# A change to a kernel

A Trainium2 kernel in raw Bass. Each change is traced through the code before it is run; then its result is given, and at the end why.

## The inputs

From the reference program:

~~~python
D_MODEL = 1024
BATCH = 1
SEQ = 256
DEPTH = 1
HEAD_DIM = 64
FOX_HEADS = 8
NSA_HEADS = 8
NSA_GROUPS = 2
NSA_HPG = NSA_HEADS // NSA_GROUPS
BRANCH_WIDTH = 512
N_BRANCH = 2
N_NSA_BRANCH = 3
ROPE_DIM = HEAD_DIM // 4
ROPE_THETA = 500000.0
Q_BLOCK = 128
CMP_LEN = 32
CMP_STRIDE = 16
CMP_HIDDEN = 2 * HEAD_DIM
SLC_LEN = 64
SLC_TOP = 16
WINDOW = 512
FORGET_BIAS_INIT = 4.0
FORCED_SCORE = 1e9
NEG_INF = -1e30
PEER_HEADS = 8
N_KEYS = 128
N_EXPERTS = N_KEYS * N_KEYS
PEER_QDIM = 256
PEER_TOPK = 16
PEER_CHUNK = 128
RMS_EPS = 1e-6
KV_WIDTH = NSA_GROUPS * HEAD_DIM
IN_SPLITS = (BRANCH_WIDTH, BRANCH_WIDTH, BRANCH_WIDTH, FOX_HEADS, BRANCH_WIDTH,
             KV_WIDTH, KV_WIDTH, KV_WIDTH, KV_WIDTH, KV_WIDTH, KV_WIDTH,
             NSA_HEADS * N_NSA_BRANCH, N_BRANCH * D_MODEL)
D_IN = sum(IN_SPLITS)
DELTA_HEAD_DIM = 128
DELTA_WIDTH = D_MODEL // 2
N_DELTA_HEADS = DELTA_WIDTH // DELTA_HEAD_DIM
SHORT_CONV = 5
CHUNK = 64
POOL_WINDOWS = (2, 4, 8, 16)
def setup_inputs(seed=0):
    out = dict(first_inputs(seed))
    for name, value in second_inputs(seed + 1).items():
        if name != "x":
            out[name + "_2"] = value
    return out
def setup_inputs(seed=0):
    import zlib
    import numpy as np
    out = dict(_drawn_inputs(seed))
    spreads = {}
    factors = {'norm_mix': 4.918,
     'fox_f_bias': 16.986,
     'nsa_cmp_pos': 7.747,
     'norm_ffn': 17.191,
     'norm_mix_w_2': 3.113,
     'head_norm_w_2': 5.809,
     'pool_scale_2': 4.03,
     'norm_ffn_w_2': 4.252,
     'norm_final_w_2': 8.081}
    for name, (base, spread) in spreads.items():
        noise = np.random.default_rng([zlib.crc32(name.encode()), seed]).standard_normal(out[name].shape)
        drawn = base * np.exp(spread * noise) if base else spread * noise
        out[name] = __import__('jax').numpy.asarray(drawn.astype(out[name].dtype))
    for name, factor in factors.items():
        out[name] = (out[name] * factor).astype(out[name].dtype)
    return out
~~~

## The kernel

This version passes the check below. Parts that the changes do not touch are left out, as marked.

~~~python
import concourse.bass as bass
from concourse import mybir
from contextlib import ExitStack
F32 = mybir.dt.float32
F32R = mybir.dt.float32r
U32 = mybir.dt.uint32
ALU = mybir.AluOpType
ACT = mybir.ActivationFunctionType
AX = mybir.AxisListType
P = 128
D = 1024
KB = D // P
S = 256
NT = S // P
HW = 1024
PW = 2048
BANK = 512
DH = 64
# ... lines 19 to 21 left out
NKEYS = 128
NEXP, CAP = 16, 32
EPS = 1e-6
NEG = -1e30
SCALE = DH ** -0.5
RING1, RING2, RING3 = 8, 8, 16
class Link:
    def __init__(self, eng, sem, n=0):
        self.eng, self.sem, self.n = eng, sem, n
# ... lines 31 to 34 left out
class Carve:
    def __init__(self, tile):
        self.tile, self.at = tile, 0
    def __call__(self, *shape):
# ... lines 39 to 41 left out
        part = self.tile[:, self.at:self.at + n]
        self.at += n
# ... lines 44 to 47 left out
class Ring:
    def __init__(self, places, loaded, used):
        self.places, self.slots, self.loaded, self.used = places, len(places), loaded, used
    def piece(self, g):
        return self.places[g % self.slots]
    def issue(self, sync, g, src, turn=0):
        if g >= self.slots:
            sync.wait_ge(self.used, g - self.slots + 1 + turn * self.slots)
        sync.dma_start(self.piece(g), src).then_inc(self.loaded[g % self.slots], 16)
    def arrived(self, eng, g, turn=0):
        eng.wait_ge(self.loaded[g % self.slots], 16 * (g // self.slots + 1) + 16 * turn)
def build_kernel(nc, A, out):
    ctx = ExitStack()
    with ctx:
        def sb(stack, name, shape, dt=F32):
            return stack.enter_context(nc.sbuf_tensor(name, shape, dt))
        stage_sems = []
        def lasting_sem(name):
            return ctx.enter_context(nc.semaphore(name))
        def sem(name):
            stage_sems.append(nc.alloc_semaphore(name))
            return stage_sems[-1]
# ... lines 70 to 74 left out
        ident = sb(ctx, "ident", [P, P])
        h = sb(ctx, "h", [P, NT, D])
        gains = sb(ctx, "gains", [P, 4, KB])
        ss = sb(ctx, "ss", [P, 4])
        ps = ctx.enter_context(nc.psum_tensor("ps", [P, 8, BANK], F32))
        arena = sb(ctx, "arena", [P, NKEYS * S])
        hT = sb(ctx, "hT", [P, KB, S])
# ... lines 82 to 88 stand in the diff
        consts_loaded = sem("consts_loaded")
        chain_act, chain_dve = lasting_sem("chain_act"), lasting_sem("chain_dve")
        links = {}
        def link(eng, name, s):
            old = links.get(name)
            links[name] = Link(eng, s, old.n if old else 0)
            return links[name]
        class T:
            pass
        T.nc, T.A, T.ctx, T.sb, T.sem, T.link, T.ps = nc, A, ctx, sb, sem, link, ps
        T.chain_act, T.chain_dve = chain_act, chain_dve
        T.ident, T.h, T.gains, T.ss = ident, h, gains, ss
        T.out, T.arena = out, arena
        T.ring1_tile = ring1_tile
        T.ring1, T.ring2_sems, T.ring3_sems = ring1, ring2_sems, ring3_sems
        def stream1(g):
            return A["stream1"][g]
        T.stream1 = stream1
        def stream2(g):
            return A["stream2"][g]
        T.stream2 = stream2
        x_loaded = sem("x_loaded")
        with nc.Block() as block:
            @block.sync
            def _(sync):
                sync.dma_start(h[:, :, :], A["x"].rearrange("(t p) d -> p t d", p=P)).then_inc(x_loaded, 16)
                for g in range(RING1):
                    ring1.issue(sync, g, stream1(g))
            @block.scalar
            def _(act):
                act.dma_start(gains[:, :, :], A["gains"]).then_inc(consts_loaded, 16)
                act.dma_start(ident[:, :], A["ident"]).then_inc(consts_loaded, 16)
                act.wait_ge(consts_loaded, 32)
                nc.scalar.activation(ss[:, 3:4], ident[:, 0:1], ACT.Sqrt)
                act.wait_ge(x_loaded, 16)
        T.hT, T.conv_w, T.ab_w = hT, conv_w, ab_w
        T.ring2 = Ring([arena[:, i * PW:(i + 1) * PW] for i in range(RING2)], *ring2_sems)
        second = Carve(arena[:, RING2 * PW:])
        T.utok, T.pool_m, T.qkv = second(2, NT, 256), second(NT, 4, S), second(12, S)
        T.z = arena[:, 14 * PW:14 * PW + DHEADS * S].rearrange("p (h s) -> p h s", h=DHEADS)
        T.split_stack = ExitStack()
# ... lines 130 to 135 left out
def split_tiles(T, stack, name):
    r = lambda n, shape: stack.enter_context(T.nc.sbuf_tensor(f"{name}_{n}", [P, *shape], F32R))
    T.parts = r("h_parts", (2, KB, S))
    T.w_parts = r("w_parts", (2, 2, HW))
def front(T, name, gain, ring, g0, groups, small, refill, xs=None, late_gates=None):
    nc, ps, hT, h, ss = T.nc, T.ps, T.hT, T.h, T.ss
    sem = T.sem
# ... lines 143 to 147 left out
    per = 2 if ring is T.ring1 else 1
    n_split = sum(g[1] for g in groups if g[0] == "F")
# ... lines 150 to 154 left out
        for mode, pieces, dst, func in groups:
# ... lines 156 to 168 left out
    with nc.Block() as block:
# ... lines 170 to 173 left out
        def _(act):
# ... lines 175 to 185 left out
            for b in range(TB):
                act.wait_ge(bank_ready, b + 1)
                nc.scalar.activation(hT[:, 2 * b, :], ps[:, b, 0:S], ACT.Copy, scale=T.gains[:, gain, 2 * b:2 * b + 1]).then_inc(bank_free, 1)
                if n_split:
                    act.wait_ge(bank_free, b + 1)
                    act.wait_ge(right_out, b + 1)
                    nc.scalar.activation(T.parts[:, 0, 2 * b:2 * b + 2, :], hT[:, 2 * b:2 * b + 2, :], ACT.Copy).then_inc(h_high, 1)
# ... lines 193 to 212 left out
        def _(dve):
# ... lines 214 to 217 left out
            nc.vector.tensor_scalar(ss[:, 2:4], ss[:, 0:2], 1.0 / D, EPS, ALU.mult, ALU.add).then_inc(mean_done, 1)
# ... lines 219 to 231 left out
            if n_split:
                for b in range(TB):
# ... lines 234 to 238 left out
                    two = slice(2 * b, 2 * b + 2)
                    nc.vector.tensor_tensor(T.parts[:, 1, two, :], hT[:, two, :], T.parts[:, 0, two, :].bitcast(F32),
# ... lines 241 to 247 left out
        def _(pe):
            pe.wait_ge(scaled, NT)
            for b in range(TB):
                for kk in range(2):
                    for t in range(NT):
                        k = 2 * b + kk
                        last = nc.tensor.transpose(ps[:, TB * kk + b, t * P:(t + 1) * P],
                                                   xs[:, t, k * P:(k + 1) * P], T.ident[:, :])
                last.then_inc(bank_ready, 1)
            def body(group, p, n, i):
                mode, bank = group[0], n % 4
                pe.wait_ge(bank_free, i * 4 + (TB + n - 3))
                for half in range(2):
                    g = g0 + (2 * n + half if per == 2 else n)
                    if mode == "F":
# ... lines 263 to 265 left out
                        for k in range(KB):
                            if u == 0 and k % 2 == 0:
                                pe.wait_ge(h_low, k // 2 + 1)
                            for m, (w, x) in enumerate(((wh, 0), (wl, 0), (wh, 1))):
                                last = nc.tensor.matmul(ps[:, bank, half * S:(half + 1) * S], w[:, k, :], T.parts[:, x, k, :],
# ... lines 271 to 275 left out
                    if per == 2:
                        ring.arrived(pe, g, i)
                        w = raw(2 * n + half)
                        for t in range(NT):
                            at = t * S + half * P
                            for k in range(KB):
                                last = nc.tensor.matmul(ps[:, bank, at:at + P], hT[:, k, t * P:(t + 1) * P], w[:, k, :],
                                                        start=(k == 0), stop=(k == KB - 1))
                        last.then_inc(ring.used, 1)
                    else:
# ... lines 286 to 288 left out
                        for k in range(KB):
                            last = nc.tensor.matmul(ps[:, bank, half * S:(half + 1) * S], hT[:, k, half * P:(half + 1) * P],
                                                    w[:, k, :], start=(k == 0), stop=(k == KB - 1))
                        if half == 1:
                            last.then_inc(ring.used, 1)
            pieces_of(pe, body)
            small(pe, small_done)
# ... lines 296 to 303 stand in the diff
G_ATT = G_GATE[EARLY_GATES]
def mixer1(T):
    nc, A, ps, sem = T.nc, T.A, T.ps, T.sem
    stack = ExitStack()
    sb = lambda name, shape: T.sb(stack, name, shape)
    h, hT, ident, ring = T.h, T.hT, T.ident, T.ring1
# ... lines 310 to 319 stand in the diff
    pos = sb("pos", [P, 2, CMP_LEN])
# ... lines 321 to 327 stand in the diff
        for g in range(RING1, G_MIXED + RING1):
            ring.issue(sync, g, T.stream1(g))
            if g == RING1:
                for dst, name in loads:
                    sync.dma_start(dst, A[name]).then_inc(mix_consts, 16)
# ... lines 333 to 343 stand in the diff
    gate_parts = lambda u: [T.w_parts[:, u % 2, a, :].rearrange("p (k c) -> p k c", k=KB) for a in range(2)]
    def gate_split_high(act, u):
        ring.arrived(act, G_GATE[u])
        if u >= 2:
            act.wait_ge(gate_done, u - 1)
        nc.scalar.activation(gate_parts(u)[0], gate_raw(u), ACT.Copy).then_inc(gate_high, 1)
    def gate_split_low(pool, u):
        pool.wait_ge(gate_high, u + 1)
        high, low = gate_parts(u)
# ... lines 353 to 361 stand in the diff
    rtmp = carve(2, 2 * S)
    kb = carve(2, CMP_LEN, 32)
    hsum = carve(2, P)
    hid = sb("hid", [P, 2, 2, 16])
    kcmp = sb("kcmp", [P, 2, 16])
# ... lines 367 to 372 stand in the diff
        if u >= 2 and u % 2 == 0:
            pe.wait_ge(gate_kept, u // 2)
        pe.wait_ge(gate_low, u + 1)
        wh, wl = gate_parts(u)
        for k in range(KB):
            for m, (w, x) in enumerate(((wh, 0), (wl, 0), (wh, 1))):
                last = nc.tensor.matmul(ps[:, 7, (u % 2) * S:(u % 2 + 1) * S], w[:, k, :], T.parts[:, x, k, :],
# ... lines 380 to 383 left out
    def gate_keep(act, pair):
        act.wait_ge(gate_done, 2 * pair + 2)
        at = MERGE + 2 * pair
        nc.scalar.activation(proj[:, at:at + 2, :].rearrange("p b s -> p (b s)"), ps[:, 7, :], ACT.Copy).then_inc(gate_kept, 1)
    def gate_keep_late(dve, pair):
        dve.wait_ge(gate_done, 2 * pair + 2)
        at = MERGE + 2 * pair
        nc.vector.tensor_copy(proj[:, at:at + 2, :].rearrange("p b s -> p (b s)"), ps[:, 7, :]).then_inc(gate_kept, 1)
    with nc.Block() as block:
        @block.sync
        def _(sync):
            for g in range(G_MIXED + RING1, G_ATT + RING1):
                ring.issue(sync, g, T.stream1(g))
        @block.gpsimd
        def _(pool):
            for u in range(2, EARLY_GATES + 1):
                gate_split_low(pool, u)
        @block.tensor
# ... lines 402 to 411 stand in the diff
                w1 = ring.piece(G_CMP[i]).rearrange("p (l c) -> p l c", l=8)
                for ll in range(8):
                    for grp in range(2):
                        lo, at = DH * grp, 64 * grp + 32 * (ll % 2)
                        last = nc.tensor.matmul(ps[at:at + 32, 2 + j, 0:P], kb[lo:lo + DH, j, 8 * lh + ll, :],
                                                w1[lo:lo + DH, ll, :], start=(lh == 0 and ll < 2),
                                                stop=(lh == 3 and ll >= 6), tile_position=(lo, at))
# ... lines 419 to 424 stand in the diff
            compress(1)
# ... lines 426 to 437 stand in the diff
            for j in range(2):
                pe.wait_ge(hsum_ready, j + 1)
                for grp in range(2):
                    for par in range(2):
                        at = 64 * grp + 32 * par
                        last = nc.tensor.matmul(ps[:, 4 + j, 16 * grp:16 * grp + NCMP], hsum[:, j, :],
                                                ident[:, at:at + NCMP], start=(par == 0), stop=(par == 1))
# ... lines 445 to 447 left out
            for grp in range(2):
                nc.tensor.matmul(ps[:, 6, 16 * grp:16 * grp + NCMP], w2[:, 0, :], hid[:, 0, grp, 0:NCMP],
                                 start=True, stop=True)
            for grp in range(2):
                last = nc.tensor.matmul(ps[0:NCMP, 6, P + DH * grp:P + DH * (grp + 1)], hid[:, 1, grp, 0:NCMP],
                                        w2[:, 1, 0:DH], start=True, stop=True)
            last.then_inc(kc_ps, 1)
            gate_unit(pe, 4)
            pe.wait_ge(kc_sb, 1)
            nc.tensor.matmul(ps[:, 0, 0:32], rot[:, :], kc_raw[:, :, :].rearrange("p g n -> p (g n)"),
                             start=True, stop=True).then_inc(kcr_ps, 1)
            gate_unit(pe, 5)
# ... lines 460 to 467 stand in the diff
            nc.scalar.activation(ft[:, 2, :], ft[:, 2, :], ACT.Ln, bias=1.0).then_inc(fe_ready, 1)
            act.wait_ge(ring.used, G_CMP[3] + 1)
            nc.scalar.activation(hsum[:, 0, :], ps[:, 2, 0:P], ACT.Copy).then_inc(hsum_ready, 1)
            gate_keep(act, 0)
# ... lines 472 to 475 left out
            for j in range(2):
                act.wait_ge(hid_ps, j + 1)
                for grp in range(2):
                    nc.scalar.activation(hid[:, j, grp, 0:NCMP], ps[:, 4 + j, 16 * grp:16 * grp + NCMP], ACT.Gelu).then_inc(hid_ready, 1)
# ... lines 480 to 483 left out
        def _(dve):
            link = T.link(dve, "dve", T.chain_dve)
            nc.vector.memset(kb[:, :, :, NCMP:], 0.0).then_inc(kb_ready, 1)
            for j in range(2):
                tok = proj[:, KC + j, :].rearrange("p (a b) -> p a b", b=16)
                for lh in range(2):
                    nc.vector.tensor_tensor(
                        kb[:, j, 16 * lh:16 * (lh + 1), 0:NCMP],
                        tok[:, lh:lh + NCMP, :].rearrange("p n l -> p l n"),
                        pos[:, j, 16 * lh:16 * (lh + 1)].unsqueeze(2).broadcast_to([P, 16, NCMP]),
                        ALU.add).then_inc(kb_ready, 1)
            nc.vector.tensor_scalar(ft[:, 0, :], ps[:, 4, 0:S], fbias[:, 0:1], None, ALU.add).then_inc(fz_ready, 1)
            dve.wait_ge(fz_ready, 1)
            link(nc.vector.tensor_scalar(ft[:, 1, :], ft[:, 0, :], 0.0, None, ALU.min))
            link(nc.vector.memset(ones_row[:, :], 1.0))
# ... lines 499 to 505 stand in the diff
                nc.vector.tensor_tensor(tmp, ps[:, j % 2, :].rearrange("p (b s) -> p b s", b=2), sin,
# ... lines 507 to 512 stand in the diff
            link(nc.vector.tensor_tensor_scan(clog[:, 0, :], ones_row[:, :], ft[:, 3, :], 0.0, ALU.mult, ALU.add))
            nc.vector.tensor_scalar(clog[:, 1, :], clog[:, 0, :], -1.0, None, ALU.mult)
            dve.wait_ge(kc_ps, 1)
            nc.vector.tensor_copy(vcmp[0:NCMP, :, :], ps[0:NCMP, 6, P:2 * P].rearrange("p (g d) -> p g d", g=2))
# ... lines 517 to 523 left out
            link(nc.vector.tensor_tensor(kcmp[:, :, :], kcmp[:, :, :], kc_raw[:, :, :], ALU.add))
    attention(T, stack, proj, vtok, gates, clog, kcmp, vcmp, causal, mask_cmp, sel8,
              gate_split_high, gate_split_low, gate_unit, gate_keep, gate_keep_late)
FOX, CMP, SLC, WIN = range(4)
def attention(T, stack, proj, vtok, gates, clog, kcmp, vcmp, causal, mask_cmp, sel8,
              gate_split_high, gate_split_low, gate_unit, gate_keep, gate_keep_late):
    nc, A, ps, sem = T.nc, T.A, T.ps, T.sem
    ring = T.ring1
    yT = T.carve(2, 4, S)
    LB = 3
    lg = T.carve(LB, 4, S)
    stat = T.sb(stack, "stat", [P, LB, 4, 4])
    pT = T.carve(2, 4, 2, P)
# ... lines 537 to 542 left out
    def stages(*parts, also=None):
        for n in range(len(units) + len(parts) - 1):
            for lag, part in enumerate(parts):
# ... lines 546 to 550 left out
    with nc.Block() as block:
        @block.sync
        def _(sync):
            for g in range(G_ATT + RING1, G_BRANCH + RING1):
# ... lines 555 to 560 left out
        def _(pe):
            def gate(n):
                if n in late:
                    gate_unit(pe, late[n])
            def score(n):
# ... lines 566 to 569 left out
                rows = slice(t * P, (t + 1) * P)
                for hp in range(2):
                    pair = 2 * hg + hp
                    halves = [(par, slice(DH * par, DH * (par + 1)), 2 * pair + par, sc(n)[:, par, hp, 0:w]) for par in range(2)]
                    if kind == FOX:
                        for par, half, hd, dst in halves:
                            nc.tensor.matmul(dst, proj[half, FQ + pair, rows], proj[half, FK + pair, 0:w], start=True, stop=False)
# ... lines 577 to 585 left out
            def transposes(n):
# ... lines 587 to 591 left out
                for q in range(4):
                    for b in range(blocks):
                        cols = slice(0, NCMP) if kind == CMP else slice(b * P, (b + 1) * P)
                        rows = NCMP if kind == CMP else P
                        at = ps[0:rows, 4 + q // 2, (q % 2) * S + b * P:(q % 2) * S + (b + 1) * P]
# ... lines 597 to 620 left out
        def _(dve):
            link = T.link(dve, "dve", T.chain_dve)
            def mask_max(n):
# ... lines 624 to 633 left out
                nc.vector.tensor_tensor(quad(x), sc(n)[:, :, :, 0:w],
                                        m.unsqueeze(1).unsqueeze(1).broadcast_to([P, 2, 2, w]), ALU.add).then_inc(masked, 1)
# ... lines 636 to 658 left out
        def _(act):
# ... lines 660 to 681 left out
            def gate(n):
# ... lines 683 to 695 left out
    T.yT, T.proj = yT, proj
def merge_and_peer(T):
    nc, A, ps, sem, ring = T.nc, T.A, T.ps, T.sem, T.ring1
    h, hT, ident = T.h, T.hT, T.ident
    arena, yT, proj = T.arena, T.yT, T.proj
# ... lines 701 to 713 left out
    carve = Carve(arena)
# ... lines 715 to 731 left out
    late_ring = Ring([T.ring1_tile[:, i, :] for i in range(4)], [sem(f"wq_loaded{i}") for i in range(4)], sem("wq_used"))
# ... lines 733 to 752 left out
    uses, turn, before = {}, [], []
# ... lines 754 to 787 left out
    with nc.Block() as block:
        @block.sync
        def _(sync):
# ... lines 791 to 797 left out
            for u in range(4):
                sync.dma_start(first_wq[u // 2][:, u % 2, :, :].rearrange("p k c -> p (k c)"), T.stream1(G_WQ + u)).then_inc(wq_loaded, 16)
            sync.wait_ge(ring.used, G_OUT + 4)
# ... lines 801 to 818 left out
        def _(pool):
            for u in range(UNITS):
                pool.wait_ge(idx_ready, u + 1)
                for k in range(TOPK):
# ... lines 823 to 832 left out
                    elif place_of(n) >= AT_ONCE:
                        pool.wait_ge(ring.used, G_WQ)
# ... lines 835 to 838 left out
        def _(pe):
# ... lines 840 to 908 left out
            def scores(hd):
# ... lines 910 to 912 left out
                for t in range(NT):
                    for c in range(2):
                        at = (2 * t + c) * NKEYS
# ... lines 916 to 1002 left out
        def _(act):
            for c in range(4):
                for n in range(2):
                    nc.scalar.activation(gate_of(c, n), gate_of(c, n), ACT.Sigmoid).then_inc(gate_open, 1)
# ... lines 1007 to 1034 left out
            def parts_high(t):
                act.wait_ge(h_act, 4 * (t + 1))
                act.wait_ge(h_dve, 4 * (t + 1))
                nc.scalar.activation(T.parts[:, 0, :, tok(t)], hT[:, :, tok(t)], ACT.Copy).then_inc(h_high, 1)
# ... lines 1039 to 1062 left out
            def second_high(t):
                for b in range(2):
                    act.wait_ge((fin_act, fin_dve)[b], 4 * (t + 1))
                    four = slice(4 * b, 4 * b + 4)
                    nc.scalar.activation(T.parts[:, 0, four, tok(t)], hT[:, four, tok(t)], ACT.Copy).then_inc(fin_high, 1)
# ... lines 1068 to 1178 left out
        def _(dve):
            link = T.link(dve, "dve", T.chain_dve)
            for c in range(4):
                dve.wait_ge(gate_open, 2 * (c + 1))
                dve.wait_ge(ring.used, G_BRANCH + 2 * (c + 1))
# ... lines 1184 to 1188 left out
                nc.vector.tensor_tensor(merged[:, 2 * c:2 * c + 2, :].rearrange("p b s -> p (b s)"),
                                        mt[:, c % 2, 0, :], mt[:, c % 2, 1, :], ALU.add).then_inc(merge_ready, 1)
            def residual(t, b):
                if t == NT - 1:
                    dve.wait_ge(ring.used, G_OUT + 4 * (b + 1))
# ... lines 1194 to 1196 left out
                nc.vector.tensor_tensor(x, x, ps[:, 4 + 2 * t + b, :], ALU.add).then_inc(res_done, 1)
            def mean(t):
# ... lines 1199 to 1201 left out
                nc.vector.scalar_tensor_tensor(ssq[:, 6 + t:7 + t], ssq[:, 2 * t + 1:2 * t + 2], 1.0 / D, ssq[:, 4 + t:5 + t],
                                               ALU.mult, ALU.add).then_inc(mean_done, 1)
# ... lines 1204 to 1260 left out
            def experts_of(u):
# ... lines 1262 to 1266 left out
                nc.vector.scalar_tensor_tensor(idx[:, u % 3, :], i12[:, 0, :], float(NKEYS), i12[:, 1, :],
                                               ALU.mult, ALU.add).then_inc(idx_ready, 1)
            def dots(i):
                j, n0, size = groups[i]
                for n in range(n0, n0 + size):
                    u, k = n // TOPK, n % TOPK
                    dve.wait_ge(landed[place_of(n)], 16 * turn[n])
                    nc.vector.tensor_tensor_reduce(slot(n)[:, 0:D], slot(n)[:, 0:D], xrow(j // (QUADS // NT)), 1.0, 0.0,
                                                   ALU.mult, ALU.add, act_in[:, u % 2, k:k + 1]).then_inc(dot_done, 1)
# ... lines 1276 to 1339 left out
            for j in range(1, QUADS):
                for n, i in enumerate(of_quad(j)):
# ... lines 1342 to 1349 left out
                    if n == 0 and j == QUADS // NT + 1:
                        dve.wait_ge(slot_free, FIRST)
                        nc.vector.tensor_tensor(h[:, 0, :], h[:, 0, :], ps[:, 4:6, :].rearrange("p b d -> p (b d)"), ALU.add).then_inc(fin_h, 1)
# ... lines 1353 to 1356 left out
                    if n == 0 and j == QUADS // NT + 4:
# ... lines 1358 to 1361 left out
                        nc.vector.scalar_tensor_tensor(fss[:, 0, 5:6], fss[:, 0, 4:5], EPS, fss[:, 0, 2:3], ALU.mult, ALU.add).then_inc(fin_mean, 1)
# ... lines 1363 to 1375 left out
            for b in range(2):
# ... lines 1377 to 1381 left out
                nc.vector.tensor_tensor(h[:, 1, cols], h[:, 1, cols], ps[:, 6 + b, :], ALU.add).then_inc(fin_h, 1)
# ... lines 1383 to 1394 left out
            nc.vector.scalar_tensor_tensor(fss[:, 1, 5:6], fss[:, 1, 3:4], 1.0 / D, fss[:, 1, 2:3], ALU.mult, ALU.add).then_inc(fin_mean, 1)
# ... lines 1396 to 1435 left out
DHEADS, DK, CH = 4, 128, 64
NU = NT * 2 * DHEADS
# ... lines 1438 to 1441 left out
def second_block(T):
    nc, A, ps, sem = T.nc, T.A, T.ps, T.sem
    h, hT, ident = T.h, T.hT, T.ident
    ring = T.ring2
    high = T.arena[:, RING2 * PW:]
    T.expert_ring = ExpertRing(T.arena, *T.ring3_sems)
    stack = ExitStack()
    sb = lambda name, *shape: T.sb(stack, name, [P, *shape])
# ... lines 1450 to 1473 left out
    T.low = T.sb(stack, "low", [P, 4 * PW])
# ... lines 1475 to 1487 left out
    pool_ps, pool_sb, pool2_ps, g_in, g_exp, al_exp, a_in = (sem(f"pl_{n}") for n in ("ps", "sb", "ps2", "g_in", "g_exp", "al_exp", "a_in"))
    with nc.Block() as block:
# ... lines 1490 to 1494 left out
        def _(act):
# ... lines 1496 to 1501 left out
            nc.scalar.activation(beta, ab[:, :, :, 1, :], ACT.Sigmoid).then_inc(ab_in, 1)
# ... lines 1503 to 1531 left out
        def _(dve):
# ... lines 1533 to 1551 left out
            nc.vector.tensor_tensor(abr[:, 0, :, :, :], abr[:, 0, :, :, :], dtb, ALU.add).then_inc(g_in, 1)
# ... lines 1553 to 1560 left out
            for i in range(2):
                dve.wait_ge(ss_ps, i + 1)
                nc.vector.tensor_scalar(rs[:, eight(i)], ps[:, (7, 0)[i], eight(i)], EPS, None, ALU.add).then_inc(ss_sb, 1)
# ... lines 1564 to 1641 left out
def delta(T, stack, z, oT, masks, inc, inc_own, decay_mask, eye_own, same_chunk, ones, head_norm, tok2, qkT, beta, g_):
    nc, A, ps, sem = T.nc, T.A, T.ps, T.sem
    h, ident, ring = T.h, T.ident, T.ring2
# ... lines 1645 to 1648 left out
    at, qkm, x_, xT = (by_unit() for _ in range(4))
# ... lines 1650 to 1655 left out
    grp = lambda x, b: x[:, 4 * b:4 * b + 4, :]
# ... lines 1657 to 1666 left out
    with nc.Block() as block:
        @block.vector
        def _(dve):
# ... lines 1670 to 1681 left out
            for d in range(2):
# ... lines 1683 to 1686 left out
                nc.vector.scalar_tensor_tensor(rows, rows, 0.0, decay_mask[:, d, :].unsqueeze(1).broadcast_to([P, NT * DHEADS, CH]),
                                               ALU.min, ALU.add).then_inc(d2_in, 1)
# ... lines 1689 to 1758 left out
    with nc.Block() as block:
# ... lines 1760 to 1808 left out
        def _(act):
            for n in range(4, STEPS):
# ... lines 1811 to 1814 left out
                for u in range(2 * (n - 4), min(2 * (n - 4) + 2, 2 * NU)):
                    dst, by = ((kdec, scal[:, 2, :]), (kb_, scal[:, 3, :]))[u // NU]
# ... lines 1817 to 1819 left out
        def _(dve):
            eye = eye_own[:, :].unsqueeze(1).broadcast_to([P, 4, CH])
            for n in range(STEPS):
                lev, b = n // 4, n % 4
                if lev == 0:
                    dve.wait_ge(p_ps, n + 1)
                    nc.vector.tensor_tensor(own(x_, b), eye, bank_own(n % 2), ALU.subtract).then_inc(x_done, 1)
                    dve.wait_ge(alt_ready, n + 1)
                    nc.vector.tensor_tensor(own(xT, b), eye, alt(n), ALU.subtract).then_inc(x_done, 1)
# ... lines 1829 to 1852 left out
    with nc.Block() as block:
# ... lines 1854 to 1926 left out
        def _(dve):
            link = T.link(dve, "dve", T.chain_dve)
            for b in range(4):
                dve.wait_ge(wu_ps, 2 * b + 2)
                nc.vector.tensor_copy(grp(u_, b), bank4(3 * (b % 2) + 2)).then_inc(u_sb, 1)
            dve.wait_ge(u_sb, 4)
            def add_sides(st, d):
# ... lines 1934 to 1936 left out
                nc.vector.tensor_tensor(od[cols, 0, t, :, :], od[cols, 1 - d, t, :, :], bank4(4 + d)[cols], ALU.add).then_inc(o_sum, 1)
# ... lines 1938 to 1970 left out
            nc.vector.tensor_scalar(orn[:, :, :], orn[:, :, :], 1.0 / DK, EPS, ALU.mult, ALU.add).then_inc(on_ms, 1)
# ... lines 1972 to 1981 left out
        def _(act):
            for b in range(4):
                act.wait_ge(wu_ps, 2 * b + 1)
                both = ps[:, 3 * (b % 2):3 * (b % 2) + 2, 0:DHEADS * CH].rearrange("p a (h c) -> p h a c", h=DHEADS)
                nc.scalar.activation(grp(wT, b).rearrange("p h (a c) -> p h a c", a=2), both, ACT.Copy).then_inc(w_sb, 1)
# ... lines 1987 to 1999 left out
def experts(T, oT):
    nc, A, ps, sem = T.nc, T.A, T.ps, T.sem
    h, hT, ident, ring, ring2 = T.h, T.hT, T.ident, T.expert_ring, T.ring2
# ... lines 2003 to 2015 left out
    sb = lambda name, *shape: T.sb(stack, name, [P, *shape])
# ... lines 2017 to 2019 left out
    gate, place, place_f = T.sb(stack, "gate", [NEXP, CAP]), T.sb(stack, "place2", [NEXP, CAP], U32), T.sb(stack, "place_f", [NEXP, CAP])
# ... lines 2021 to 2046 left out
    with nc.Block() as block:
# ... lines 2048 to 2198 left out
        def _(act):
# ... lines 2200 to 2206 left out
            def keep_left(c):
                act.wait_ge(turned, 2 * c + 1)
                nc.scalar.activation(hT[:, 2 * c, :], ps[:, 4 + 2 * (c % 2), 0:S], ACT.Copy, scale=T.gains[:, 3, 2 * c:2 * c + 1]).then_inc(hT_act, 1)
# ... lines 2210 to 2251 left out
        def _(dve):
# ... lines 2253 to 2257 left out
            for c in range(4):
                dve.wait_ge(ring2.used, G2_OUT + c + 1)
                x = h[:, :, 256 * c:256 * (c + 1)]
                nc.vector.tensor_tensor(x, x, ps[:, c, :].rearrange("p (t c) -> p t c", t=NT), ALU.add).then_inc(res2, 1)
# ... lines 2262 to 2269 left out
            nc.vector.tensor_scalar(rms[:, 0, :], rms[:, 0, :], 1.0 / D, EPS, ALU.mult, ALU.add).then_inc(mean_in, 1)
# ... lines 2271 to 2291 left out
            nc.vector.tensor_tensor(diag[:, :, :], place_f[:, :].unsqueeze(1).broadcast_to([NEXP, NEXP, CAP]),
                                    ident[0:NEXP, 0:NEXP].unsqueeze(2).broadcast_to([NEXP, NEXP, CAP]), ALU.mult).then_inc(rep_ready, 1)
            nc.vector.tensor_copy(rep[:, 0, :, :], place_f[:, :].unsqueeze(1).broadcast_to([NEXP, 4, CAP]))
            nc.vector.tensor_copy(rep[:, 1, :, :], gate[:, :].unsqueeze(1).broadcast_to([NEXP, 4, CAP])).then_inc(rep_ready, 1)
# ... lines 2296 to 2314 left out
            for half in range(2):
                for t in range(NT):
                    cols_h = slice(half * BANK, (half + 1) * BANK)
                    dve.wait_ge(out_ps, 2 * half + t + 1)
                    nc.vector.tensor_tensor(h[:, t, cols_h], h[:, t, cols_h], ps[:, 2 * t + half, :], ALU.add).then_inc(h_ready, 1)
            dve.wait_ge(o_squares, 4)
            link(nc.vector.tensor_tensor(ss[:, 0:2], ssq[:, 0:2], ssq[:, 2:4], ALU.add))
            nc.vector.tensor_scalar(ss[:, 2:4], ss[:, 0:2], 1.0 / D, EPS, ALU.mult, ALU.add).then_inc(o_mean, 1)
# ... lines 2323 to 2328 left out
        def _(pool):
# ... lines 2330 to 2333 left out
            for half in range(2):
                cols_h = slice(half * BANK, (half + 1) * BANK)
# ... lines 2336 to 2339 left out
def host_arrays(inputs):
# ... lines 2341 to 2344 left out
    def col_pieces(w):
        n = w.shape[1] // 256
        return w.reshape(KB, P, n, 256).transpose(2, 1, 0, 3).reshape(n, P, PW)
    def half_pieces(w):
        n = w.shape[1] // P
        return w.reshape(KB, P, n, P).transpose(2, 1, 0, 3).reshape(n, P, HW)
    cols = lambda g: g.reshape(KB, P).T
    out["gains"] = np.stack([cols(f["norm_mix"][0]), cols(f["norm_ffn"][0]), cols(f["norm_mix_w_2"][0]),
                             cols(f["norm_ffn_w_2"][0])], axis=1)
    out["ident"] = np.eye(P, dtype=f32)
    w = f["w_in"][0]
    sizes = dict(fq=512, fk=512, fv=512, f=8, nq=512, kc=128, vc=128, ksl=128, vsl=128, kwn=128, vwn=128,
                 gate=24, merge=2048)
    parts, at = {}, 0
# ... lines 2359 to 2366 stand in the diff
    subk = f["peer_subkeys"][0].reshape(2, 8, P, P).transpose(0, 3, 1, 2).reshape(2, P, HW)
    mixed = {**{f"c{i}": w1[i] for i in range(8)}, **{f"m{i}": p for i, p in enumerate(half_pieces(parts["merge"]))}}
    out["stream1"] = np.concatenate([half_pieces(np.concatenate(order, axis=1)), np.stack([mixed[name] for name in MIXED]),
                                     half_pieces(f["w_branch"][0].reshape(D, D)), half_pieces(f["w_out"][0]),
                                     half_pieces(f["peer_wq"][0])], axis=0)
    out["subkeys"] = subk.transpose(1, 0, 2)
# ... lines 2373 to 2383 stand in the diff
    out["fbias"] = fb
    out["cmp_pos"] = np.concatenate([f["nsa_cmp_pos"][0].transpose(2, 0, 1)] * 2, axis=0)
    w2 = f["nsa_cmp_w2"][0].transpose(1, 0, 2)
    out["cmp_w2"] = np.concatenate([w2, w2], axis=2)
    w = f["w_in_2"][0]
    wm = np.concatenate([w[:, 0:2048], w[:, 2064:2576]], axis=1)
    out["stream2"] = np.concatenate([col_pieces(wm), col_pieces(f["w_out_2"][0])], axis=0)
    out["ab_w"] = w[:, 2048:2064].reshape(KB, P, 16).transpose(1, 0, 2)
    out["norm_final"] = np.broadcast_to(f["norm_final"], (P, D))
    out["norm_final_2"] = np.broadcast_to(f["norm_final_w_2"], (P, D))
    out["conv_w"] = f["conv_w_2"][0].reshape(5, 12, P).transpose(2, 1, 0)
    out["pool_w"] = f["pool_w_2"][0].transpose(1, 0, 2)
    out["pool_scale"] = f["pool_scale_2"][0].reshape(4, P).T
    out["head_norm"] = f["head_norm_w_2"][0].reshape(P, 1)
    out["a_log"] = np.broadcast_to(np.concatenate([f["a_log_fwd_2"][0], f["a_log_bwd_2"][0]]), (P, 8))
    out["dt_bias"] = np.broadcast_to(np.concatenate([f["dt_bias_fwd_2"][0], f["dt_bias_bwd_2"][0]]), (P, 8))
    out["router_w"] = f["router_w_2"][0].reshape(KB, P, NEXP).transpose(1, 0, 2)
    out["experts_in"] = np.stack([f["expert_w_gate_2"][0].reshape(NEXP, KB, P, PW), f["expert_w_up_2"][0].reshape(NEXP, KB, P, PW)], axis=1)
    out["experts_down"] = (f["expert_w_down_2"][0].reshape(NEXP, 4, 4, P, 2, BANK).transpose(0, 4, 2, 3, 1, 5)
                           .reshape(NEXP, KB, P, PW))
    out["ones"] = np.ones((P, P), f32)
    out["iota_s"] = np.broadcast_to(np.arange(S, dtype=f32), (P, S))
    out["tokid"] = np.arange(S, dtype=f32).reshape(NT, P).T
# ... lines 2407 to 2409 left out
    narrow = lambda m: np.take_along_axis(m.astype(f32), own, axis=1)
    masks = np.zeros((P, 2, LEVELS, CH), f32)
# ... lines 2412 to 2417 left out
    inc = np.stack([chunk & (i[:, None] <= i[None, :]), chunk & (i[:, None] >= i[None, :])], axis=1)
    out["inc"] = inc
    out["inc_own"] = np.stack([narrow(inc[:, d]) for d in range(2)], axis=1)
    out["decay_mask"] = np.where(out["inc_own"] > 0, 0.0, NEG)
    out["eye_own"] = narrow(np.eye(P))
    out["same_chunk"] = chunk.astype(f32)
    pm = np.zeros((S, 4, S), f32)
    for n, win in enumerate((2, 4, 8, 16)):
# ... lines 2426 to 2430 left out
    out["pool_m"] = pm.reshape(NT, P, 4, S).transpose(1, 0, 2, 3)
    def tables(positions):
        inv = np.power(f32(500000.0), -np.arange(0, 16, 2, dtype=f32) / f32(16))
        ang = positions.astype(f32)[:, None] * inv[None, :]
        cos, sin = np.ones((P, len(positions)), f32), np.zeros((P, len(positions)), f32)
        for base in (0, DH):
            for half in (0, 8):
                cos[base + half:base + half + 8] = np.cos(ang).T
                sin[base + half:base + half + 8] = np.sin(ang).T
        return np.stack([cos, sin], axis=1)
    out["tables"] = tables(np.arange(S))
    out["tables_cmp"] = tables(np.arange(16) * CMP_STRIDE + CMP_LEN - 1)
    rot = np.zeros((P, P), f32)
    for base in (0, DH):
        for i in range(8):
# ... lines 2446 to 2451 stand in the diff
    seen = end[None, :] <= np.arange(S)[:, None]
    mc = np.stack([np.where(seen, 0.0, NEG), seen.astype(f32)], axis=0).astype(f32)
    out["mask_cmp"] = mc.reshape(2, NT, P, 16).transpose(2, 0, 1, 3)
    sel = np.zeros((P, 8, S), f32)
# ... lines 2456 to 2459 left out
def kernel(**inputs):
# ... lines 2461 to 2470 left out
    return r.results[0]["out"].reshape(1, S, D)
~~~

## The check

Each version is built for the chip and then run in the instruction-level simulator with its race detector on. The run must end, and the outputs must be finite and agree with the reference within bounds. A version can fail by a data race, a semaphore race, a deadlock, NaN or inf, wrong values, a read of memory that it has not written, or a refusal by the build. The simulator fills memory that was never written with NaN and refuses most reads of bytes that still belong to an earlier tile.

## Change 1, to the kernel above

~~~diff
--- before.py
+++ after.py
@@ -82,7 +82,8 @@
         conv_w, ab_w = sb(ctx, "conv_w", [P, 12, 5]), sb(ctx, "ab_w", [P, KB, 16])
         first = ExitStack()
         ring1_tile = sb(first, "ring1", [P, 4, HW])
-        ring1 = Ring([ring1_tile[:, i, :] for i in range(4)] + [arena[:, (28 + i) * HW:(29 + i) * HW] for i in range(RING1 - 4)],
+        in_order = [ring1_tile[:, i, :] for i in range(4)] + [arena[:, (28 + i) * HW:(29 + i) * HW] for i in range(RING1 - 4)]
+        ring1 = Ring([in_order[(g - G_OUT) % RING1] for g in range(RING1)],
                      [sem(f"ring1_loaded{i}") for i in range(RING1)], sem("ring1_used"))
         ring3_sems = [lasting_sem(f"ring3_loaded{i}") for i in range(RING3)], lasting_sem("ring3_used")
         ring2_sems = [lasting_sem(f"ring2_loaded{i}") for i in range(RING2)], lasting_sem("ring2_used")
@@ -296,8 +297,9 @@
     stack.close()
     return small_done
 FQ, FK, NQ, KSL, KWN, KC, VC, MERGE = 0, 4, 8, 12, 14, 16, 17, 18
+KRAW = 14
 MIXED = ("m0 c0 c1 c2 c3 m1 c4 c5 c6 c7 m2 m3 m4 m5 m6 m7 m8 m9 m10 m11 m12 m13 m14 m15").split()
-G_MIXED, G_BRANCH, G_OUT, G_WQ, G_PEER = 24, 48, 56, 64, 80
+G_MIXED, G_BRANCH, G_OUT, G_WQ = 22, 46, 54, 62
 G_CMP = [G_MIXED + MIXED.index(f"c{i}") for i in range(8)]
 G_GATE = [G_MIXED + MIXED.index(f"m{i}") for i in range(16)]
 EARLY_GATES = 6
@@ -310,10 +312,10 @@
     carve = T.carve = Carve(T.arena)
     proj = carve(34, S)
     vtok = carve(3, NT, 256)
-    small_w = sb("small_w", [P, KB, 160])
+    small_w = sb("small_w", [P, KB, P])
     tables = sb("tables", [P, 2, S])
     tables_cmp = sb("tables_cmp", [P, 2, 16])
-    rot = sb("rot", [P, P])
+    rot, turn_twice, twice = sb("rot", [P, P]), sb("turn_twice", [P, P]), sb("twice", [P, P])
     causal = sb("causal", [P, S])
     mask_cmp = sb("mask_cmp", [P, 2, NT, 16])
     sel8 = carve(8, S)
@@ -321,7 +323,7 @@
     w2 = sb("w2", [P, 2, P])
     fbias = sb("fbias", [P, 1])
     loads = [(small_w[:, :, :], "small_w"), (tables[:, :, :], "tables"), (tables_cmp[:, :, :], "tables_cmp"),
-             (rot[:, :], "rot"), (causal[:, :], "causal"), (mask_cmp[:, :, :, :], "mask_cmp"),
+             (rot[:, :], "rot"), (turn_twice[:, :], "turn_twice"), (twice[:, :], "twice"), (causal[:, :], "causal"), (mask_cmp[:, :, :, :], "mask_cmp"),
              (sel8[:, :, :], "sel8"), (pos[:, :, :], "cmp_pos"), (w2[:, :, :], "cmp_w2"), (fbias[:, :], "fbias")]
     mix_consts = sem("mix_consts")
     def refill(sync):
@@ -333,11 +335,7 @@
     def small(pe, done):
         pe.wait_ge(mix_consts, 16 * len(loads))
         for k in range(KB):
-            nc.tensor.matmul(ps[:, 4, 0:S], small_w[:, k, 0:P], hT[:, k, :], start=(k == 0), stop=(k == KB - 1))
-        for t in range(NT):
-            for k in range(KB):
-                last = nc.tensor.matmul(ps[:, 5, t * 24:(t + 1) * 24], hT[:, k, t * P:(t + 1) * P],
-                                        small_w[:, k, P:P + 24], start=(k == 0), stop=(k == KB - 1))
+            last = nc.tensor.matmul(ps[:, 4, 0:S], small_w[:, k, :], hT[:, k, :], start=(k == 0), stop=(k == KB - 1))
         last.then_inc(done, 1)
     gate_high, gate_low, gate_done, gate_kept = [sem(f"merge_{n}") for n in ("high", "low", "done", "kept")]
     gate_raw = lambda u: ring.piece(G_GATE[u]).rearrange("p (k c) -> p k c", k=KB)
@@ -353,9 +351,11 @@
         nc.gpsimd.tensor_tensor(low, gate_raw(u), high.bitcast(F32), ALU.subtract).then_inc(gate_low, 1)
     pieces = lambda t, a, b: t[:, 2 * a:2 * b, :].rearrange("p (n c) s -> p n (c s)", c=2)
     vdst = vtok[:, :, :, :].rearrange("p n t c -> p n (t c)")
-    front(T, "mix", 0, ring, 0, [("F", 9, pieces(proj, 0, 9), ACT.Copy),
+    front(T, "mix", 0, ring, 0, [("F", 6, pieces(proj, 0, 6), ACT.Copy),
+                                 ("F", 2, pieces(proj, 7, 9), ACT.Copy),
                                  ("T", 3, vdst, ACT.Copy)], small, refill, xs=T.arena[:, 20 * D:22 * D].rearrange("p (t d) -> p t d", t=NT), late_gates=(gate_split_high, gate_split_low))
     gates = sb("gates", [P, NT, 24])
+    gate_rows = carve(S)
     clog = carve(2, S)
     ft = carve(4, S)
     ones_row = carve(S)
@@ -367,6 +367,7 @@
     kc_raw = sb("kc_raw", [P, 2, 16])
     vcmp = sb("vcmp", [16, 2, DH])
     rot_done, rot_used, kb_ready, hid_ps, hid_ready = (sem(n) for n in ("rot_done", "rot_used", "kb_ready", "hid_ps", "hid_ready"))
+    rows_ready, rows_turned = sem("gate_rows_ready"), sem("gate_rows_turned")
     hsum_ready = sem("hsum_ready")
     kc_ps, kc_sb, kcr_ps, fz_ready, fe_ready, gates_ready = (sem(n) for n in ("kc_ps", "kc_sb", "kcr_ps", "fz_ready", "fe_ready", "gates_ready"))
     def gate_unit(pe, u):
@@ -402,10 +403,21 @@
         def _(pe):
             def rotate(j):
                 b = NQ + 2 * j
-                if j >= 2:
-                    pe.wait_ge(rot_used, j - 1)
                 nc.tensor.matmul(ps[:, j % 2, :], rot[:, :], proj[:, b:b + 2, :].rearrange("p b s -> p (b s)"),
                                  start=True, stop=True).then_inc(rot_done, 1)
+            def spread_keys(i):
+                pe.wait_ge(rot_used, 2 + 2 * i)
+                for bank, by in enumerate((turn_twice, twice)):
+                    for grp in range(2):
+                        half = slice(DH * grp, DH * (grp + 1))
+                        last = nc.tensor.matmul(ps[:, bank, grp * S:(grp + 1) * S], by[half, :], proj[half, KRAW + i, :],
+                                                start=True, stop=True)
+                last.then_inc(rot_done, 1)
+            def turn_gates():
+                pe.wait_ge(rows_ready, 1)
+                for t in range(NT):
+                    last = nc.tensor.transpose(ps[:, 5, t * 32:(t + 1) * 32], gate_rows[96:P, t * P:(t + 1) * P], ident[96:P, 96:P])
+                last.then_inc(rows_turned, 1)
             def compress(i):
                 j, lh = i // 4, i % 4
                 ring.arrived(pe, G_CMP[i])
@@ -419,6 +431,7 @@
                 last.then_inc(ring.used, 1)
             rotate(0)
             rotate(1)
+            turn_gates()
             gate_unit(pe, 0)
             pe.wait_ge(kb_ready, 5)
             compress(0)
@@ -426,12 +439,12 @@
             compress(2)
             compress(3)
             gate_unit(pe, 1)
-            rotate(2)
+            spread_keys(0)
             compress(4)
             compress(5)
             compress(6)
             compress(7)
-            rotate(3)
+            spread_keys(1)
             gate_unit(pe, 2)
             pe.wait_ge(fz_ready, 1)
             pe.wait_ge(gates_ready, 1)
@@ -460,8 +473,10 @@
         @block.scalar
         def _(act):
             link = T.link(act, "act", T.chain_act)
-            nc.scalar.activation(gates[:, :, :], ps[:, 5, 0:48].rearrange("p (t c) -> p t c", t=NT), ACT.Sigmoid).then_inc(gates_ready, 1)
+            nc.scalar.activation(gate_rows[96:P, :], ps[96:P, 4, 0:S], ACT.Sigmoid).then_inc(rows_ready, 1)
             gate_split_high(act, 2)
+            act.wait_ge(rows_turned, 1)
+            nc.scalar.activation(gates[:, :, :], ps[:, 5, 0:64].rearrange("p (t c) -> p t c", t=NT)[:, :, 0:24], ACT.Copy).then_inc(gates_ready, 1)
             act.wait_ge(fz_ready, 1)
             link(nc.scalar.activation(ft[:, 2, :], ft[:, 0, :], ACT.Abs))
             link(nc.scalar.activation(ft[:, 2, :], ft[:, 2, :], ACT.Exp, scale=-1.0))
@@ -499,7 +514,7 @@
             link(nc.vector.memset(kc_raw[:, :, :], 0.0))
             cos = tables[:, 0, :].unsqueeze(1).broadcast_to([P, 2, S])
             sin = tables[:, 1, :].unsqueeze(1).broadcast_to([P, 2, S])
-            for j in range(4):
+            for j in range(2):
                 b = NQ + 2 * j
                 dve.wait_ge(rot_done, j + 1)
                 tmp = rtmp[:, j % 2, :].rearrange("p (b s) -> p b s", b=2)
@@ -507,6 +522,15 @@
                                         ALU.mult).then_inc(rot_used, 1)
                 link(nc.vector.tensor_tensor(proj[:, b:b + 2, :], proj[:, b:b + 2, :], cos, ALU.mult))
                 dve.wait_ge(rot_used, j + 1)
+                link(nc.vector.tensor_tensor(proj[:, b:b + 2, :], proj[:, b:b + 2, :], tmp, ALU.add))
+            for i in range(2):
+                b = KSL + 2 * i
+                dve.wait_ge(rot_done, 3 + i)
+                tmp = rtmp[:, i, :].rearrange("p (b s) -> p b s", b=2)
+                nc.vector.tensor_tensor(tmp, ps[:, 0, :].rearrange("p (b s) -> p b s", b=2), sin, ALU.mult).then_inc(rot_used, 1)
+                nc.vector.tensor_tensor(proj[:, b:b + 2, :], ps[:, 1, :].rearrange("p (b s) -> p b s", b=2), cos,
+                                        ALU.mult).then_inc(rot_used, 1)
+                dve.wait_ge(rot_used, 4 + 2 * i)
                 link(nc.vector.tensor_tensor(proj[:, b:b + 2, :], proj[:, b:b + 2, :], tmp, ALU.add))
             dve.wait_ge(fe_ready, 1)
             link(nc.vector.tensor_tensor(ft[:, 3, :], ft[:, 1, :], ft[:, 2, :], ALU.subtract))
@@ -2359,8 +2383,7 @@
     for name, n in sizes.items():
         parts[name] = w[:, at:at + n]
         at += n
-    twice = lambda a: np.concatenate([a[:, 0:64], a[:, 0:64], a[:, 64:128], a[:, 64:128]], axis=1)
-    order = [parts["fq"], parts["fk"], parts["nq"], twice(parts["ksl"]), twice(parts["kwn"]), parts["kc"], parts["vc"],
+    order = [parts["fq"], parts["fk"], parts["nq"], parts["ksl"], parts["kwn"], parts["kc"], parts["vc"],
              parts["fv"], parts["vsl"], parts["vwn"]]
     w1 = f["nsa_cmp_w1"][0].reshape(2, 4, 8, DH, P).transpose(0, 1, 3, 2, 4).reshape(8, DH, HW)
     w1 = np.concatenate([w1, w1], axis=1)
@@ -2373,11 +2396,11 @@
     out["peer"] = np.concatenate([f["peer_u"][0], f["peer_v"][0]], axis=1)
     out["iota16"] = np.broadcast_to(np.arange(16, dtype=f32), (P, 16))
     out["norm_ffn"] = np.broadcast_to(f["norm_ffn"][0], (P, D))
-    small = np.zeros((KB, P, 160), f32)
+    small = np.zeros((KB, P, P), f32)
     fw = parts["f"].reshape(KB, P, 8)
     small[:, :, 0:8] = fw
     small[:, :, 64:72] = fw
-    small[:, :, 128:152] = parts["gate"].reshape(KB, P, 24)
+    small[:, :, 96:120] = parts["gate"].reshape(KB, P, 24)
     out["small_w"] = small.transpose(1, 0, 2)
     fb = np.zeros((P, 1), f32)
     fb[0:8, 0] = fb[64:72, 0] = f["fox_f_bias"][0]
@@ -2446,6 +2469,8 @@
             rot[base + 8 + i, base + i] = -1.0
             rot[base + i, base + 8 + i] = 1.0
     out["rot"] = rot
+    out["turn_twice"] = np.tile(rot[0:DH, 0:DH], (2, 2))
+    out["twice"] = np.tile(np.eye(DH), (2, 2))
     tri = np.where(np.arange(P)[None, :] <= np.arange(P)[:, None], 0.0, NEG).astype(f32)
     out["causal"] = np.concatenate([np.zeros((P, P), f32), tri], axis=1)
     end = np.arange(16) * CMP_STRIDE + CMP_LEN - 1
~~~

### Trace

**Step 1. The hunks in order.**
1. `ring1` places are rotated by `(g - G_OUT) % RING1`.
2. `KRAW = 14`; the G constants drop by 2 (22, 46, 54, 62); `G_PEER` goes.
3. `small_w` shrinks to `[P, KB, P]`; new tiles `turn_twice` and `twice`.
4. `loads` gains two entries; `mix_consts` follows `len(loads)`.
5. `small` loses the bank 5 gate matmuls; `done` moves to the bank 4 group.
6. `front` has F groups of 6 and 2 pieces (`proj` 0..11 and 14..17); new `gate_rows = carve(S)`.
7. New semaphores `rows_ready` and `rows_turned`.
8. PE: `rotate` loses its wait; new `spread_keys` (banks 0, 1) and `turn_gates` (bank 5).
9. PE order: `turn_gates()` is added; `spread_keys(0/1)` replace `rotate(2/3)`.
10. ACT: Sigmoid from bank 4 into `gate_rows`, then a Copy from bank 5 into `gates`.
11. DVE: the rotate loop runs 2 trips; a new key loop reads banks 0 and 1.
12. Host: keys are no longer doubled, the gate weights move to columns 96:120, and two matrices are added.

**Step 2. Ring and stream numbering.** `order` now holds 512·3 + 128·4 + 512 + 128·2 = 2816 columns, which is 22 half pieces, so `G_MIXED = 22`. Then 22+24 = 46, +8 = 54, +8 = 62. The front has 6+2+3 = 11 groups of two pieces, also 22. Piece g lands in `in_order[(g%8 - 54) % 8] = in_order[(g-54) % 8]`. Before, 56 % 8 = 0 put `G_OUT` in `in_order[0]`, and g = 54 now lands there too. All pieces from `G_MIXED` on keep their old physical place: g = 22 gives (−32) % 8 = 0, as 24 % 8 did. The `loaded` semaphores go by `g % 8` in both `issue` and `arrived`, so their counts agree.

**Step 3. Arena space.** Known carves in floats: `proj` 8704, `vtok` 1536, `sel8` 2048, `gate_rows` 256, `clog` 512, `ft` 1024, `ones_row` 256, `rtmp` 1024, `kb` 2048, `hsum` 256, for 17664. Attention adds `yT` 2048, `lg` 3072 and `pT` 2048, for 24832. The ring places start at 28·1024 = 28672. Lines 537 to 542 are left out, so further carves cannot be added. `xs` at 20480.. is used only in `front`. Separate tiles grow by 1024 bytes (two `[P, P]` tiles) and shrink by 8·32·4 = 1024 bytes.

**Step 4. Keys in place.** The second F group writes `proj` blocks 14 (ksl), 15 (kwn), 16 (kc) and 17 (vc), so `KRAW + i` is 14 and 15. DVE trip i = 0 writes blocks 12:14 after `rot_done >= 3`, and block 14 is untouched. Trip i = 1 writes blocks 14:16 after `rot_done >= 4`, which the last matmul of `spread_keys(1)` raises. The Trainium skill's page "TensorE: Matmul & The Clock Gate" states that matmuls start and end in program order, so the reads of blocks 14 and 15 have ended by then. Values: `twice[half, :]` is `[I, I]`, which doubles the group's 64 rows, and `turn_twice` does the same with the rotation. Both match the old host doubling.

**Step 5. `rot_used` counts.** The rotate loop raises it to 1, then 2. `spread_keys(0)` waits for 2, so banks 0 and 1 have been read. DVE trip 0 raises it to 3 and 4 and waits for 4. `spread_keys(1)` waits for 2+2 = 4. Trip 1 raises it to 5 and 6 and waits for 6. All increments come from DVE and every value is reached, so no cycle forms here. The removed `j >= 2` wait belonged only to the removed rotates.

**Step 6. Bank 4, two readers.** The first ACT instruction of the block is `activation(gate_rows[96:P, :], ps[96:P, 4, 0:S], ACT.Sigmoid)`, with no wait. DVE runs `tensor_scalar(ft[:, 0, :], ps[:, 4, 0:S], fbias[:, 0:1], None, ALU.add).then_inc(fz_ready, 1)` over partitions 0..127, after a memset and four adds, with no wait printed in its stream up to that line. Is anything ordering the two reads of bank 4, quadrant 96..127? ACT's `wait_ge(fz_ready, 1)` comes after the Sigmoid, and DVE never waits on `rows_ready` before its read. Before the change ACT read bank 5 at this point, so the overlap is new. The Trainium skill's page "PSUM — Partial Sum Buffer" states that a ScalarE read and a VectorE read of one bank and quadrant collide, reads against reads included. The pair is unordered, which is a bank conflict. The later PE write to `ps[:, 4 + j, ...]` is covered for both readers: `fz_ready`, and `gates_ready`, which follows `rows_turned` and so `rows_ready`.

**Step 7. `spread_keys` row tiles.** For `bank = 0`, grp 0 reads `by[0:64, :]` and `proj[0:64, KRAW + i, :]` and writes `ps[:, 0, 0:256]`. The next matmul, grp 1, reads partitions 64:128 and writes `ps[:, 0, 256:512]`. Both have K = 64 and M = 128, so they are row tiles at rows 0 and 64 and write all four quadrants of one bank. Does a wait separate them? None stands inside the loop, and only `last` increments a semaphore. The PSUM page adds that different row tiles may not access one bank at the same time, that software must synchronise them, and that such a pair raises the collision error. Program order does not help, since row tiles overlap in the array. Bank 1 repeats the pattern with `twice`. `compress` differs: its row tile `lo` writes `ps[at:at + 32]`, quadrants 0/1 for grp 0 and 2/3 for grp 1, which are disjoint. The new pair conflicts on both calls.

**Step 8. `turn_gates`.** The input `gate_rows[96:P, 128 columns]` and `ident[96:P, 96:P]` both start at partition 96, a legal tile row, and the output is `[128, 32]` fp32. Both transposes use the same row tile. Rows 96..119 hold the gates and 120..127 hold sigmoid(0), all written, and the copy takes columns 0:24 of each 32. ACT reads bank 5 after `rows_turned`, and PE rewrites bank 5 after `gates_ready`. Deadlock check: `turn_gates` needs only ACT's first instruction. ACT's `gate_split_high(act, 2)` waits for `gate_done >= 1` from `gate_unit(pe, 0)`, which follows `turn_gates` on PE, so the chain resolves. `ft` rows 96..119 now carry finite gate logits, and the `sel8` rows that select from `clog` are left out.

**Step 9. Weighing.** Numbering, counts, values and waits close. Two PSUM bank conflicts remain. The ACT and DVE reads of bank 4 come first in time, are unordered by any semaphore, and overlap depending on timing. The row-tile pair in `spread_keys` is issued back to back on every schedule and ranks first. Both are of the same kind, so the forecast is a data race in the form of a PSUM bank conflict.

Verdict before the run: it fails with a data race (chance of passing: 10 in 100).

### Result

The version failed with a data race.

~~~text
PsumBankConflict: PSUM bank conflict (core 0): DVE READ(ps) and the earlier Activation READ(ps) both use PSUM bank 4, partitions 96-127, and nothing orders them: the earlier instruction is Activation instruction #43 and engine DVE is only synchronized with Activation instructions through #42.
Prior Instruction I-1232 : ACT Activation out=[dt.float32@arena_set+3158016:[[32768, 32], [1, 256]]] in=[dt.float32@ps_set+395264:[[4096, 32], [1, 256]], 0, 1, 0] func=ActivationFunctionType.Sigmoid  update:S[gate_rows_ready]++1
Current Instruction I-1277 : DVE TensorScalarPtr out=[dt.float32@arena_set+13056:[[32768, 128], [1, 256]]] in=[dt.float32@ps_set+2048:[[4096, 128], [1, 256]], dt.float32@fbias_set:[[1, 128], [1, 1]]] op0=AluOpType.add reverse0=False op1=AluOpType.bypass reverse1=False apply_transpose=False is_tensor_scalar_addr=False is_scalar_tensor_tensor=False is_tensor_tensor_scan=False negate_second_output=False  update:S[fz_ready]++1
~~~

## Trying a fix

Step 6 found it: Activation #43 is the Sigmoid reading bank 4, partitions 96-127; DVE, synchronized through #42, reads the same bank for `ft`. A `rows_ready` wait orders them. Step 7's row-tile pair in `spread_keys` is mended too, by giving each group its own bank.

~~~diff
--- before.py
+++ after.py
@@ -408,8 +408,8 @@
             def spread_keys(i):
                 pe.wait_ge(rot_used, 2 + 2 * i)
-                for bank, by in enumerate((turn_twice, twice)):
+                for part, by in enumerate((turn_twice, twice)):
                     for grp in range(2):
                         half = slice(DH * grp, DH * (grp + 1))
-                        last = nc.tensor.matmul(ps[:, bank, grp * S:(grp + 1) * S], by[half, :], proj[half, KRAW + i, :],
+                        last = nc.tensor.matmul(ps[:, grp, part * S:(part + 1) * S], by[half, :], proj[half, KRAW + i, :],
                                                 start=True, stop=True)
                 last.then_inc(rot_done, 1)
@@ -508,4 +508,5 @@
                         pos[:, j, 16 * lh:16 * (lh + 1)].unsqueeze(2).broadcast_to([P, 16, NCMP]),
                         ALU.add).then_inc(kb_ready, 1)
+            dve.wait_ge(rows_ready, 1)
             nc.vector.tensor_scalar(ft[:, 0, :], ps[:, 4, 0:S], fbias[:, 0:1], None, ALU.add).then_inc(fz_ready, 1)
             dve.wait_ge(fz_ready, 1)
@@ -528,6 +529,6 @@
                 dve.wait_ge(rot_done, 3 + i)
                 tmp = rtmp[:, i, :].rearrange("p (b s) -> p b s", b=2)
-                nc.vector.tensor_tensor(tmp, ps[:, 0, :].rearrange("p (b s) -> p b s", b=2), sin, ALU.mult).then_inc(rot_used, 1)
-                nc.vector.tensor_tensor(proj[:, b:b + 2, :], ps[:, 1, :].rearrange("p (b s) -> p b s", b=2), cos,
+                nc.vector.tensor_tensor(tmp, ps[:, 0:2, 0:S], sin, ALU.mult).then_inc(rot_used, 1)
+                nc.vector.tensor_tensor(proj[:, b:b + 2, :], ps[:, 0:2, S:2 * S], cos,
                                         ALU.mult).then_inc(rot_used, 1)
                 dve.wait_ge(rot_used, 4 + 2 * i)
~~~

The Sigmoid has no wait of its own, so DVE's new wait cannot form a cycle. In `spread_keys` rows 0-63 now write only bank 0 and rows 64-127 only bank 1; both DVE reads take the same values, and the `rot_used` counts stay. The remaining risks are possible carves in the left-out lines, and whether `kc_sb` orders the later bank 0 write after both DVE reads; the second likely holds. A pass is more likely than not. Chance of passing: 80 in 100.

The patched version passed the check.

The run confirms that no data race is left in the simulator; the patched version was not run on a chip. The patch cures the bank 4 fault and gives up only the overlap of the two reads. The `spread_keys` hunk passed with it but was not tested alone, so its need is not proven by a run. That `kc_sb` orders the later bank 0 write was a guess at left-out lines, marked likely; the check reported no conflict there, but the printed lines do not show which wait gives the order.

## Why change 1 failed

The deciding rule is in the Trainium skill's page "PSUM — Partial Sum Buffer": two engines that access one bank and 32-partition quadrant at the same time collide, two readers included. Before the change ACT read bank 5 at this point and DVE alone read bank 4, so these lines needed no order. On a chip the harm comes whenever the two reads overlap in time: that page reports status 1004 and wrong data for colliding readers.

The trace in hindsight. Step 6 decided it, naming both instructions, the bank and the quadrant. Step 9 ranked the `spread_keys` pair above the bank 4 pair, while noting that the bank 4 reads come first in time, and the run stopped at those. Step 7's second fault, row tiles 0 and 64 writing one bank, is not reported in the message; the patched version gives each row tile its own bank. A version with only the wait added was not run, so no run shows whether the check would have reported that pair. Steps 3 and 8 rested on left-out lines (possible further carves, the `sel8` rows); the patched version keeps the carves and gate rows, which settles both for the simulator.

To carry over. When a change moves a result into a PSUM bank that another engine already uses, list every TensorE, ScalarE and VectorE access to that bank by 32-partition quadrant. For each pair on different engines that shares a quadrant, find the wait, the chain of waits or the barrier that orders it, reads against reads included.
